# A change to a kernel

A Trainium2 kernel in Tile. Each change is traced through the code before it is run; then its result is given, and at the end why.

## The inputs

From the reference program:

~~~python
D_MODEL = 2048
BATCH = 1
SEQ = 256
DEPTH = 2
N_A_LAYERS = DEPTH // 2
N_B_LAYERS = DEPTH - N_A_LAYERS
EPS = 1e-6
GLA_HEADS = 4
GLA_KEY_DIM = D_MODEL // 2
GLA_VAL_DIM = D_MODEL
GLA_HEAD_K = GLA_KEY_DIM // GLA_HEADS
GLA_HEAD_V = GLA_VAL_DIM // GLA_HEADS
GLA_GATE_RANK = 16
GLA_GATE_NORMALIZER = 16.0
GLA_CHUNK = 64
MOBA_HEADS = 16
MOBA_HEAD_DIM = D_MODEL // MOBA_HEADS
MOBA_BLOCK = 256
MOBA_TOPK = 3
MOBA_Q_CHUNK = 32
REL_BUCKETS = 32
REL_MAX_DISTANCE = 128
FFN_HIDDEN = ((8 * D_MODEL // 3 + 255) // 256) * 256
CONV_WIDTH = 3
kernel_name = "yoco_gla_moba_convffn_t5bias"
_drawn_inputs = setup_inputs
def setup_inputs(seed: int = 0) -> dict:
    key = jax.random.key(seed)
    ks = jax.random.split(key, 21)
    f32 = jnp.float32
    def nrm(k, shape, scale):
        return jax.random.normal(k, shape, f32) * scale
    def gain(k, shape):
        return 1.0 + 0.02 * jax.random.normal(k, shape, f32)
    D, KD, VD, R = D_MODEL, GLA_KEY_DIM, GLA_VAL_DIM, GLA_GATE_RANK
    HD = MOBA_HEADS * MOBA_HEAD_DIM
    F = FFN_HIDDEN
    return {
        "x": nrm(ks[0], (BATCH, SEQ, D), 1.0),
        "gla_norm": gain(ks[1], (N_A_LAYERS, D)),
        "gla_w_in": nrm(ks[2], (N_A_LAYERS, D, 2 * KD + 2 * VD), D ** -0.5),
        "gla_gk_w1": nrm(ks[3], (N_A_LAYERS, D, R), D ** -0.5),
        "gla_gk_w2": nrm(ks[4], (N_A_LAYERS, R, KD), R ** -0.5),
        "gla_gk_b": nrm(ks[5], (N_A_LAYERS, KD), 0.1),
        "gla_o_norm": gain(ks[6], (N_A_LAYERS, GLA_HEAD_V)),
        "gla_w_out": nrm(ks[7], (N_A_LAYERS, VD, D), VD ** -0.5),
        "kv_norm": gain(ks[8], (D,)),
        "kv_w": nrm(ks[9], (D, 2 * HD), D ** -0.5),
        "k_norm_w": gain(ks[10], (MOBA_HEAD_DIM,)),
        "moba_norm": gain(ks[11], (N_B_LAYERS, D)),
        "moba_w_q": nrm(ks[12], (N_B_LAYERS, D, HD), D ** -0.5),
        "moba_q_norm": gain(ks[13], (N_B_LAYERS, MOBA_HEAD_DIM)),
        "moba_w_out": nrm(ks[14], (N_B_LAYERS, HD, D), HD ** -0.5),
        "rel_bias": nrm(ks[15], (REL_BUCKETS, MOBA_HEADS), 0.2),
        "ffn_norm": gain(ks[16], (DEPTH, D)),
        "ffn_w_up": nrm(ks[17], (DEPTH, D, 2 * F), D ** -0.5),
        "ffn_conv_w": nrm(ks[18], (DEPTH, CONV_WIDTH, 2 * F), CONV_WIDTH ** -0.5),
        "ffn_conv_b": nrm(ks[19], (DEPTH, 2 * F), 0.02),
        "ffn_w_down": nrm(ks[20], (DEPTH, F, D), F ** -0.5),
    }
def setup_inputs(seed=0):
    import zlib
    import numpy as np
    out = dict(_drawn_inputs(seed))
    spreads = {}
    factors = {'gla_o_norm': 4.389,
     'kv_norm': 8.0,
     'k_norm_w': 8.0,
     'moba_norm': 8.0,
     'moba_q_norm': 8.0,
     'ffn_norm': 3.051,
     'ffn_conv_b': 3.02,
     'rel_bias': 3.101}
    for name, (base, spread) in spreads.items():
        noise = np.random.default_rng([zlib.crc32(name.encode()), seed]).standard_normal(out[name].shape)
        drawn = base * np.exp(spread * noise) if base else spread * noise
        out[name] = __import__('jax').numpy.asarray(drawn.astype(out[name].dtype))
    for name, factor in factors.items():
        out[name] = (out[name] * factor).astype(out[name].dtype)
    return out
~~~

## The kernel

This version passes the check below. Parts that the changes do not touch are left out, as marked.

~~~python
import math
from contextlib import ExitStack, nullcontext
import concourse.bass as bass
import concourse.tile as tile
from concourse import mybir
from concourse._compat import with_exitstack
F32 = mybir.dt.float32
F32R = mybir.dt.float32r
I32 = mybir.dt.int32
AF = mybir.ActivationFunctionType
OP = mybir.AluOpType
AX = mybir.AxisListType
PSUM = bass.MemoryType.PSUM
DRAM = bass.MemoryType.DRAM
D = 2048
S = 256
KT = D // 128
NP = KT // 2
KD = 1024
VD = 2048
GH = 4
HV = VD // GH
MH = 16
F = 5632
FT = F // 128
EPS = 1e-6
NEG = -3.0e38
C_GN, C_KVN, C_MN, C_FN, C_ON, C_KN, C_QN, C_CW = 0, 16, 32, 48, 80, 84, 85, 86
C_CB = C_CW + 2 * 3 * 2 * FT
NC_COLS = C_CB + 2 * 2 * FT
def _order(text):
    return [(int(k.rstrip("+^")), k[len(k.rstrip("+^")):]) for k in text.split()]
LAG = 8
UP_LAG = (8, 11)
EARLY = (1, 3)
ASIDE = (5, 7, 9, 11, 13, 15, 16)
MADE = {5: 0, 17: (1, 4), 7: 1, 9: 2, 11: 3, 19: (4, 4), 13: 5, 15: 6, 16: 7, 12: 9, 14: 11, 10: 8, 8: 10, 18: 6, 6: 4}
FIRST = "0 1+ 2 3+ 4 5+ 7+ 6 9+ 11+ 8 13+ 15+ 10 16+ 17+ 18 19+ 12+ 14+ 20 21"
ORDERS = [[_order(FIRST), _order("0 2 4 6 1+ 3+ 5+ 7+ 9+ 11+ 13+ 18 15^ 14+ 16+ 17^ 19+ 12^ 10+ 8^ 20 21")],
          [_order(FIRST), _order("0 1+ 3+ 5+ 2 7+ 9+ 11+ 4 13^ 15+ 16+ 17^ 6+ 18^ 19+ 12^ 14+ 10^ 8+ 20 21")]]
def _tail(order):
    return min(3, len(order) - 1 - max(i for i, (_, seven) in enumerate(order) if seven))
class WeightStream:
    AHEAD = 2
    def __init__(self, tc, raw, parts):
        self.tc, self.nc, self.raw, self.parts = tc, tc.nc, raw, parts
        self.halves = []
        self.tiles, self.split = {}, {}
        self.n_dma = self.n_split = 0
        self.cuts, self.lead = {}, {}
        self.loads, self.holds, self.row = [], {}, None
        self.slot, self.first, self.x_low = None, None, None
    def _half(self, src, deep, far, home=""):
        self.halves.append((src, deep, far, home))
    @staticmethod
    def rows(w, g, c0, n=2048):
        return w[g, 128 * c0:128 * (c0 + n)].rearrange("(p c) -> p c", p=128)
    def add(self, w, g, cols, deep):
        for c0 in range(0, cols, 2048):
            n = min(2048, cols - c0)
            rows = self.rows(w, g, c0, n)
            for o in range(0, n, 1024):
                self._half(rows[:, o:o + 1024], deep, 7)
    def add_quads(self, w, g, order, parked):
        for i, (_, seven) in enumerate(order):
            rows = self.rows(w, g, 2048 * i)
            if seven:
                self._half(rows[:, 512:1024], True, 10)
                self._half(rows[:, 1024:2048], True, 10)
                for o in (0, 1024):
                    self._half(parked[g, i][:, o:o + 1024], True, 10, seven)
            else:
                for o in (0, 1024):
                    self._half(rows[:, o:o + 1024], True, 10)
    def buffer(self, name="wraw"):
        return self.raw.tile([128, 1024], F32, name=name, tag="half")
    def start(self, engine, dst, src):
        n = len(self.loads)
        with self.tc.issue_after(self.row) if self.row and n < 32 else nullcontext():
            d = engine.dma_start(dst, src)
        self.loads.append(d.ins)
        if engine is self.nc.sync:
            self.row = d.ins
        if n in self.holds:
            self.behind(d, self.holds[n])
        return d
    def behind(self, d, n):
        self.tc.add_manual_dep(d.ins, self.loads[n].name,
                               mybir.DependencyInfo(mybir.DependencyClass.Sync, mybir.DependencyReason.DATA))
    def _dma(self, upto):
        while self.n_dma < min(upto, len(self.halves)):
            n = self.n_dma
            src, _, _, home = self.halves[n]
            width = src.shape[1]
            t = self.slot([128, 1024], F32, "sums") if home == "^" else self.buffer("ahead" if home else "wraw")
            for a, b in self.cuts.get(n, ((0, width),)):
                self.load = self.start(self.nc.sync, t[:, a:b], src[:, a:b])
                for job in self.lead.get((n, a), ()):
                    job()
            self.tiles[n] = t[:, :width]
            self.n_dma += 1
    def prefetch(self, i):
        nc = self.nc
        while self.n_split < len(self.halves):
            n = self.n_split
            _, deep, far, _ = self.halves[n]
            if n > i + self.AHEAD + deep:
                break
            self._dma(n + 1)
            src = self.tiles.pop(n)
            hi = self.parts.tile([128, 1024], F32R, name="whi")
            lo = self.parts.tile([128, 1024], F32R, name="wlo")
            for a, b in ((0, 512), (512, 1024)) if n < 4 else ((0, src.shape[1]),):
                with self.tc.issue_after(self.first) if n + a else nullcontext():
                    self.high = nc.scalar.copy(hi[:, a:b], src[:, a:b])
                with nullcontext() if n + a else self.tc.issue_after(self.x_low):
                    self.low = nc.vector.tensor_sub(lo[:, a:b], src[:, a:b], hi[:, a:b].bitcast(F32))
            self.split[n] = (hi, lo)
            self.n_split += 1
            self._dma(n + 1 + far)
    def get(self, i, less=0):
        self.prefetch(i - less)
        return self.split.pop(i)
@with_exitstack
def trunk(ctx: ExitStack, tc: tile.TileContext, xT, cst, msk, w1p, w2a, w_k, w_qa, w_v2, w_v, w_gt, w_got2, w_got,
          w_up02, w_up0, w_dn0, w_kk, w_kv, w_mq2, w_mq, w_mot, w_up12, w_up1, w_dn1, rel, out):
    nc = tc.nc
    V, A, T = nc.vector, nc.scalar, nc.tensor
    keep = ctx.enter_context(tc.tile_pool(name="keep", bufs=1))
    big = ctx.enter_context(tc.tile_pool(name="big", bufs=32))
    raw = ctx.enter_context(tc.tile_pool(name="raw", bufs=10))
    parts = ctx.enter_context(tc.tile_pool(name="parts", bufs=4))
    tmp = ctx.enter_context(tc.tile_pool(name="tmp", bufs=6))
    small = ctx.enter_context(tc.tile_pool(name="small", bufs=2))
    acc_ps = ctx.enter_context(tc.tile_pool(name="acc_ps", bufs=3, space=PSUM))
    mis_ps = ctx.enter_context(tc.tile_pool(name="mis_ps", bufs=2, space=PSUM))
    dram = ctx.enter_context(tc.tile_pool(name="dram", bufs=1, space=DRAM))
    def slot(shape, dt, name):
        return big.tile(shape, dt, name=name, tag="slot")
    def temp(name, shape=(128, 2, S), dt=F32):
        return tmp.tile(list(shape), dt, name=name, tag="temp")
    def bank(name, shape):
        return mis_ps.tile(list(shape), F32, name=name, tag="bank")
    ws = WeightStream(tc, raw, parts)
    ahead = [[(g, i) for g, order in enumerate(orders) for i, (_, seven) in enumerate(order) if seven]
             for orders in ORDERS]
    parked = []
    for layer, todo in enumerate(ahead):
        t = dram.tile([len(todo), 128, 2048], F32, name=f"tsum{layer}")
        parked.append({at: t[n] for n, at in enumerate(todo)})
    plan = [(w_v2, 1, 16384), (w_k, 2, 8192), (w_qa, 2, 8192), (w_v, 2, 8192), (w_gt, 4, 8192), (w_got2, 1, 16384), (w_got, 2, 8192),
            (w_up02, 1, 16384), (w_up0, FT // 2 - 2, 8192), (w_dn0, 2, None),
            (w_mq2, 1, 16384), (w_mq, 2, 8192), (w_kk, 4, 8192), (w_kv, 4, 8192), (w_mot, 4, 8192),
            (w_up12, 1, 16384), (w_up1, FT // 2 - 2, 8192), (w_dn1, 2, None)]
    for w, groups, cols in plan:
        for g in range(groups):
            if cols:
                ws.add(w, g, cols, False)
            else:
                layer = int(w is w_dn1)
                ws.add_quads(w, g, ORDERS[layer][g], parked[layer])
    ws.slot = slot
    hs = [slot([128, 2, 2, S], F32, f"h{p}") for p in range(NP // 2)]
    h = [hs[p // 2][:, p % 2] for p in range(NP)]
    cs = keep.tile([128, NC_COLS], F32, name="cs")
    mk = keep.tile([128, 256], F32, name="mk")
    ones = keep.tile([128, 128], F32R, name="ones")
    one = keep.tile([128, 1], F32, name="one")
    kqw = keep.tile([128, 1], F32, name="kqw")
    mhalf = keep.tile([128, 8], F32, name="mhalf")
# ... lines 171 to 174 left out
    for _ in range(10):
        T.matmul(junk, ones, idle, start=True, stop=True)
    V.memset(one, 1.0)
    gn = keep.tile([128, KT], F32, name="gn")
    V.memset(mhalf, -0.5)
    def load_x(p):
        for i in range(2) if p == 0 else (slice(0, 2),):
            ws.start(nc.sync if p else A, h[p][:, i], xT[p].rearrange("a (b c) -> a b c", b=2)[:, i])
    ws.cuts = {n: ((0, 512), (512, 1024)) for n in range(2)}
    for p, at in ((0, (0, 0)), (1, (1, 512)), (2, (3, 0)), (3, (5, 0)), (4, (7, 0)), (5, (9, 0)), (6, (11, 0)),
                  (7, (13, 0))):
        ws.lead.setdefault(at, []).append(lambda p=p: load_x(p))
    w1f = slot([128, KT, 16], F32, "w1f")
    w2s = slot([17, KD], F32, "w2s")
    def load_rest():
        ws.holds.update((len(ws.loads) + i, 12) for i in range(4))
        ws.start(nc.sync, w1f.rearrange("a b c -> a (b c)"), w1p)
        ws.start(nc.sync, w2s, w2a)
        ws.start(nc.sync, cs, cst)
        ws.start(nc.sync, mk, msk)
    ws.lead[15, 0] = [load_rest]
    ws.lead[0, 0].append(lambda: nc.sync.dma_start(gn, cst[:, C_GN:C_GN + KT]))
    ws._dma(6)
    A.preload_act_table_set("natural_log_exp_and_others")
    ident = mk[:, 0:128]
    tri = mk[:, 128:256].bitcast(I32)
    def col(c):
        return gn[:, c - C_GN:c - C_GN + 1] if C_GN <= c < C_GN + KT else cs[:, c:c + 1]
    def make_xw(p, c, name):
        x = slot([128, 2, 2 * S], F32R, name)
        for i in range(2):
            n = col(c + 2 * p + i)
            if ws.x_low:
                hi = A.activation(x[:, i, :S], h[p][:, i, :], AF.Copy, scale=n)
                ws.first = ws.first or hi.ins
            else:
                V.tensor_scalar(x[:, i, :S], h[p][:, i, :], n, None, op0=OP.mult)
            low = V.scalar_tensor_tensor(x[:, i, S:], h[p][:, i, :], n, x[:, i, :S].bitcast(F32),
                                         op0=OP.mult, op1=OP.subtract)
            ws.x_low = ws.x_low or low.ins
        return x
    def add_squares(p, acc):
        if p == 0:
            A.activation(acc, h[p], AF.Square)
        else:
            sq = temp("hsq")
            A.activation(sq, h[p], AF.Square)
            V.tensor_add(acc, acc, sq)
    def rsqrt(dst, src, scale, shape):
        m = temp("rs_m", shape)
        V.tensor_scalar(m, src, scale, EPS, op0=OP.mult, op1=OP.add)
        y = temp("rs_y", shape)
        A.activation(y, m, AF.Ln)
        A.activation(y, y, AF.Exp, scale=-0.5)
        u = temp("rs_u", shape)
        A.activation(u, y, AF.Square)
        V.tensor_mul(u, u, m)
        V.tensor_scalar(u, u, -0.5, 1.5, op0=OP.mult, op1=OP.add)
        V.tensor_mul(dst, y, u)
    def spread_sum(ps, sq):
        halves_ = temp("sum_parts", dt=F32R)
        split(halves_[:, 0], halves_[:, 1], sq)
        for i in range(2):
            T.matmul(ps, ones, halves_[:, i], start=i == 0, stop=i == 1)
    def token_rstd(acc, columns):
        ps = bank("sum_h", (128, S + 2))
        V.tensor_add(acc[:, 0], acc[:, 0], acc[:, 1])
        spread_sum(ps[:, :S], acc[:, 0])
        n = S + 2 if columns else S
        if columns:
            sum_columns(ps[:, S:], acc)
        r = small.tile([128, S + 2], F32, name="rstd_h")
        rsqrt(r[:, :n], ps[:, :n], 1.0 / D, (128, n))
        return r[:, :S], r[:, S:]
    def sum_columns(ps, acc):
        for t in range(2):
            T.matmul(ps[:, t:t + 1], acc[:, 0, 128 * t:128 * t + 128], one, start=True, stop=True)
    def column_rstd(acc):
        ps = bank("sum_h", (128, 2))
        V.tensor_add(acc[:, 0], acc[:, 0], acc[:, 1])
        sum_columns(ps, acc)
        m, r = (small.tile([128, 2], F32, name=n) for n in ("mean_h", "col_h"))
        V.tensor_scalar(m, ps, 1.0 / D, EPS, op0=OP.mult, op1=OP.add)
        nc.gpsimd.tensor_tensor(r, m, mhalf[:, :2], op=OP.pow)
        return r
    cur = [0]
    later = []
    def after(steps, job):
        later.append((cur[0] + steps, job))
    def make_ahead(layer, w, steps):
        def work(at):
            two = [ws.buffer("ahead") for _ in range(2)]
            b12, b11, b22, b21 = (t[:, o:o + 512] for t in two for o in (0, 512))
            jobs = [lambda: V.tensor_sub(b22, b22, b12), lambda: V.tensor_sub(b12, b12, b11),
                    lambda: V.tensor_add(b11, b22, b11), lambda: V.tensor_sub(b21, b21, b11)]
            src = ws.rows(w, at[0], 2048 * at[1])
            for t, o in zip(two, (0, 1024)):
                with tc.issue_after(ws.load.ins):
                    nc.sync.dma_start(t, src[:, o:o + 1024])
            def turn(job):
                with tc.issue_after(ws.low.ins):
                    job()
            def store():
                for t, o in zip(two, (0, 1024)):
                    nc.gpsimd.dma_start(parked[layer][at][:, o:o + 1024], t)
            for i, job in enumerate(jobs):
                after(5 + i, lambda job=job: turn(job))
            after(8, store)
        for i, at in zip(steps, ahead[layer], strict=True):
            after(i, lambda at=at: work(at))
    def after_high():
        return tc.issue_after(ws.high.ins)
    def after_low():
        return tc.issue_after(ws.low.ins)
    def step(less=0):
        due = [job for at, job in later if at <= cur[0]]
        later[:] = [(at, job) for at, job in later if at > cur[0]]
        for job in due:
            job()
        halves_ = ws.get(cur[0], less)
        cur[0] += 1
        return halves_
    def gemm_tok(xs, groups=1):
        out_ = [acc_ps.tile([128, 2, 512], F32, name="acc") for _ in range(groups)]
        for q0 in range(0, KT, 2):
            for ps in out_:
                hi, lo = step()
                for ks in ((0,), (1,)) if cur[0] < 5 and groups > 1 else ((0, 1),):
                    tiles_ = [(q0 + k, t, k * 512) for k in ks for t in range(2)]
                    for x0 in (0, S):
                        for kt, t, c in tiles_:
                            T.matmul(ps[:, t, :], xs(kt)[:, x0 + 128 * t:x0 + 128 * t + 128], hi[:, c:c + 512],
                                     start=kt == 0 and x0 == 0, stop=False)
                    for kt, t, c in tiles_:
                        T.matmul(ps[:, t, :], xs(kt)[:, 128 * t:128 * t + 128], lo[:, c:c + 512],
                                 start=False, stop=kt == KT - 1)
        ws.prefetch(cur[0])
        return out_ if groups > 1 else out_[0]
    def square(y, x, spread=False):
        def row(m, copy):
            xs_ = x[32 * m:32 * m + 32].rearrange("a t (n c b) -> a n t c b", c=4, b=32)
            for c in range(4):
                copy(y[32 * c:32 * c + 32, :, :, 32 * m:32 * m + 32], xs_[:, :, :, c])
        def row_behind(m):
            with after_high():
                row(m, A.copy)
        for m in range(4):
            if spread:
                after(2 + m, lambda m=m: row_behind(m))
            else:
                row(m, nc.gpsimd.tensor_copy)
    def squares(name, xs):
        x, y = slot([128, 2, 512], F32, name + "T"), slot([128, 4, S], F32, name)
        for t in range(2):
            with after_low():
                V.transpose(x[:, t], xs[t])
        square(y.rearrange("p n (t s) -> p n t s", t=2), x, True)
        return y
    def rows(xs):
        return lambda kt: xs[kt // 2][:, kt % 2, :]
    def bc(r):
        return r[:, None, :S].to_broadcast([128, 2, S])
    def split(dst_hi, dst_lo, src):
        A.copy(dst_hi, src)
        V.tensor_sub(dst_lo, src, dst_hi.bitcast(F32))
    class Norm:
        def __init__(self, c, name, rows=True, columns=False):
            self.c, self.name, self.rows, self.columns, self.xs = c, name, rows, columns, {}
            self.acc = keep.tile([128, 2, S], F32, name="acc_sq", tag="acc_sq")
        def operand(self, p):
            self.xs[p] = make_xw(p, self.c, self.name)
        def feed(self, p):
            self.operand(p)
            add_squares(p, self.acc)
        def close(self):
            if self.rows:
                self.rstd, self.col = token_rstd(self.acc, self.columns)
            else:
                self.col = column_rstd(self.acc)
    make_ahead(0, w_dn0, [24 + 9 * i for i in range(len(ahead[0]))])
    nrm = Norm(C_GN, "xw", columns=True)
    for p in range(2):
        nrm.operand(p)
    for p in range(2, NP):
        after(2 * p - 3, lambda p=p: nrm.operand(p))
    for p in range(NP):
        after(8 + p, lambda p=p: first_squares(p))
    after(17, nrm.close)
    def first_squares(p):
        with tc.issue_after(ws.high.ins):
            add_squares(p, nrm.acc)
    xs = rows(nrm.xs)
    vg0 = [slot([128, 2, 512], F32R, f"vg0{hd}") for hd in range(GH)]
    vg1 = [slot([128, 2, 512], F32, f"vg1{i}") for i in range(2)]
    vg = [(vg0[hd], vg1[hd // 2][:, hd % 2, :]) for hd in range(GH)]
    def v_out(v, ps, n):
        r0, r1 = (n.col[:, t:t + 1] for t in range(2))
        A.activation(v[0][:, 0, :], ps[:, 0, :], AF.Copy, scale=r0)
        V.scalar_tensor_tensor(v[0][:, 1, :], ps[:, 0, :], r0, v[0][:, 0, :].bitcast(F32),
                               op0=OP.mult, op1=OP.subtract)
        A.activation(v[1], ps[:, 1, :], AF.Copy, scale=r1)
    def mix(out_, v, n, ph, pl, p1):
        vh, vl = v[0][:, 0, n:n + 128], v[0][:, 1, n:n + 128]
        T.matmul(out_, vh, ph, start=True, stop=False)
        T.matmul(out_, vh, pl, start=False, stop=False)
        T.matmul(out_, vl, ph, start=False, stop=False)
        T.matmul(out_[:, 128:], v[1][:, n:n + 128], p1, start=False, stop=True)
    w1s = [slot([128, 8, 128], F32R, f"w1s{i}") for i in range(2)]
    w2t = slot([81, KD], F32R, "w2t")
# ... lines 384 to 395 left out
    def gate_rank():
        zps = bank("z", (128, 512))
        for kt in range(KT):
            T.matmul(zps, w1s[kt // 8][:, kt % 8, :], xs(kt), start=kt == 0, stop=kt == KT - 1)
        zt, zl = temp("zt", (16, S)), temp("zl", (16, S))
        A.copy(zt, zps[:16, S:])
        A.copy(zl, zps[32:48, :S])
        V.tensor_add(zt, zt, zl)
        V.tensor_add(zt, zt, zps[:16, :S])
        V.tensor_mul(zaug[:16, :], zt, nrm.rstd[:16, :S])
        A.copy(zst[0:17], zaug)
        A.copy(zst[32:49], zaug)
        V.tensor_sub(zst[64:81], zaug, zst[0:17].bitcast(F32))
    def gate_logits(hd):
        gp = bank("gk", (128, 2, S))
        for i in range(2):
            T.matmul(gp[:, i, :], w2t[:, (2 * hd + i) * 128:(2 * hd + i + 1) * 128], zst,
                     start=True, stop=True)
        gp = gp.rearrange("p a b -> p (a b)")
        A.activation(la[hd // 2][:, hd % 2], gp, AF.Abs)
        A.activation(ng[hd // 2][:, hd % 2], gp, AF.Relu, scale=-1.0 / 16.0)
    def gate_decay(i):
        A.activation(la[i], la[i], AF.Exp, scale=-1.0)
        A.activation(la[i], la[i], AF.Ln, bias=1.0)
        V.scalar_tensor_tensor(la[i], la[i], -1.0 / 16.0, ng[i], op0=OP.mult, op1=OP.subtract)
        for j in range(2):
            V.tensor_tensor_scan(bt[i][:, j], smask, la[i][:, j], 0.0, OP.mult, OP.add)
    def gate_split():
        for i in range(2):
            split(w1s[i][:, :, :16], w1s[i][:, :, 32:48], w1f[:, 8 * i:8 * i + 8, :])
        A.copy(w2t[0:17], w2s)
        A.copy(w2t[64:81], w2s)
        V.tensor_sub(w2t[32:49], w2s, w2t[0:17].bitcast(F32))
    after(12, gate_split)
# ... lines 430 to 432 left out
    for i in range(2):
        after(24 + 3 * i, lambda i=i: gate_decay(i))
    for hd, ps in enumerate(gemm_tok(xs, 2)):
        after(2 * hd + 1, lambda hd=hd, ps=ps: v_out(vg[hd], ps, nrm))
    def chunks(t):
        return t.rearrange("p a (c j) -> p a c j", j=64)
    def tiles(t):
        return t.rearrange("p a (c j) -> p a c j", j=128)
    kie, qq, dec = [], [], []
    def turned(ps, name, scale):
        us = [temp(name, (128, 512)) for _ in range(2)]
        for t in range(2):
            with after_high():
                A.activation(us[t], ps[:, t, :], AF.Copy, scale=scale[:, t:t + 1])
        return squares(name, us)
    def key(hd, k):
        b = bcum[hd]
        d = small.tile([128, 2, 4], F32, name="dec", bufs=4)
# ... lines 451 to 453 left out
        qk = slot([128, 2, 2 * S], F32, "qq")
        eb = temp("eb")
        with after_high():
            A.activation(eb, b, AF.Exp, scale=-1.0)
        with after_low():
            V.tensor_mul(ke[:, :, :, 0, :], tiles(k), tiles(eb))
        A.copy(ke[:, :, :, 1, 64:], ke[:, :, :, 0, 64:])
        db = temp("db")
        V.tensor_sub(chunks(db), last.to_broadcast([128, 2, 4, 64]), chunks(b))
        A.activation(db, db, AF.Exp)
# ... lines 464 to 469 left out
    def key_turn(g, ps):
        y = turned(ps, "k", nrm.col)
        for i in range(2):
            after(LAG + i, lambda i=i: key(2 * g + i, y[:, 2 * i:2 * i + 2]))
    for g in range(2):
        ps = gemm_tok(xs)
        after(0, lambda g=g, ps=ps: key_turn(g, ps))
    att = slot([128, 2, 512], F32, "att")
# ... lines 478 to 481 left out
    def gla_scores(hd):
        ke, qk = kie[hd], qq[hd]
        sp = bank("sT", (128, 384))
        jobs = [(0, 64, lambda a: ke[:, a, 0, 0, :], 0), (64, 128, lambda a: ke[:, a, 0, 1, :], 64),
                (128, 256, lambda a: qk[:, a, 384:512], 256),
                (256, 320, lambda a: ke[:, a, 1, 0, :], 128), (320, 384, lambda a: ke[:, a, 1, 1, :], 192)]
        for c0, c1, lhs, q0 in jobs:
            for a in range(2):
                T.matmul(sp[:, c0:c1], lhs(a), qk[:, a, q0:q0 + c1 - c0], start=a == 0, stop=a == 1)
        at = att[:, hd % 2, :]
        for c0 in (0, 256):
            V.copy_predicated(at[:, c0:c0 + 128], tri, sp[:, c0:c0 + 128])
        A.copy(at[:, 128:256], sp[:, 128:256])
        split(attr[:, hd % 2, 0], attr[:, hd % 2, 1], at[:, 0:256])
    def gla_values(hd):
        at, v = att[:, hd % 2, :], vg[hd]
        o = slot([128, 4, S], F32, "o")
        sq = slot([128, 4, S], F32, "osq")
        for c in range(2):
            op = bank("oT", (128, 2, S))
            for i in range(2):
                n = (2 * c + i) * 128
                mix(op[:, i, :], v, n, attr[:, hd % 2, 0], attr[:, hd % 2, 1], at[:, 256:384])
            A.copy(o[:, 2 * c:2 * c + 2, :], op)
            A.activation(sq[:, 2 * c:2 * c + 2, :], op, AF.Square)
        V.tensor_add(sq[:, 0:2, :], sq[:, 0:2, :], sq[:, 2:4, :])
        V.tensor_add(sq[:, 0, :], sq[:, 0, :], sq[:, 1, :])
        heads[hd]["o"], heads[hd]["sq"] = o, sq
    def gla_norm(hd):
        sq = heads[hd].pop("sq")
        rp = bank("sum_o", (128, S))
        spread_sum(rp, sq[:, 0, :])
        r = rstd_o[:, hd, :]
        rsqrt(r, rp, 1.0 / HV, (128, S))
        heads[hd]["r"] = r
    def query(hd, q):
        eb = temp("eb")
        with after_high():
            A.activation(eb, bcum[hd], AF.Exp)
        qk = qq[hd]
        with after_low():
            V.tensor_mul(qk[:, :, :S], q, eb)
        A.copy(qk[:, :, 256:320], qk[:, :, 128:192])
        V.tensor_mul(qk[:, :, 320:384], qk[:, :, 192:256], dec[hd][:, :, 2:3].to_broadcast([128, 2, 64]))
        for lag, job in ((2, gla_scores), (9 if hd == 3 else 4, gla_values), (11 if hd == 3 else 6, gla_norm)):
            after(lag, lambda job=job, hd=hd: job(hd))
    qcol = small.tile([128, 2], F32, name="qcol", bufs=1)
    def query_turn(g, ps):
        if g == 0:
            V.tensor_scalar(qcol, nrm.col, 1.0 / 16.0, None, op0=OP.mult)
        y = turned(ps, "q", qcol)
        for i in range(2):
            after(LAG + i, lambda i=i: query(2 * g + i, y[:, 2 * i:2 * i + 2]))
    for g in range(2):
        ps = gemm_tok(xs)
        after(0, lambda g=g, ps=ps: query_turn(g, ps))
    for hd in (2, 3):
        ps = gemm_tok(xs)
        after(0, lambda hd=hd, ps=ps: v_out(vg[hd], ps, nrm))
    go = {}
    def gate_out(p, g):
        hd, c = p // 2, p % 2
        with after_low():
            V.tensor_mul(g, g, bc(heads[hd]["r"]))
        for i in range(2):
            V.scalar_tensor_tensor(g[:, i, :], heads[hd]["o"][:, 2 * c + i, :], col(C_ON + 2 * c + i),
                                   g[:, i, :], op0=OP.mult, op1=OP.mult)
        gx = slot([128, 2, 2 * S], F32R, "go")
        split(gx[:, :, :S], gx[:, :, S:], g)
        go[p] = gx
    def gate_turn(g, ps):
        us = [temp("g", (128, 512)) for _ in range(2)]
        for t in range(2):
            A.activation(us[t], ps[:, t, :], AF.Silu, scale=nrm.col[:, t:t + 1])
        y = squares("gate", us)
        for i in range(2):
            after(LAG + i, lambda i=i: gate_out(2 * g + i, y[:, 2 * i:2 * i + 2]))
    for g in range(4):
        ps = gemm_tok(xs)
        after(0, lambda g=g, ps=ps: gate_turn(g, ps))
    def project(xs, kts, norms, two):
        def join(p, y):
            with after_low():
                V.tensor_add(h[p], h[p], y)
            for n in norms:
                n.feed(p)
        def turn(g, ps):
            y = squares("out", [ps[:, t, :] for t in range(2)])
            for i in range(2):
                after(LAG + i, lambda i=i: join(2 * g + i, y[:, 2 * i:2 * i + 2]))
        for g, ps in enumerate(gemm_tok(xs, 2) if two else ()):
            after(3 * g, lambda g=g, ps=ps: turn(g, ps))
        for g in (2, 3) if two else range(4):
            ps = gemm_tok(xs)
            after(0, lambda g=g, ps=ps: turn(g, ps))
        for n in norms:
            after(LAG + 3, n.close)
    combos, rooms_of = {}, {}
    rooms = []
    aside = dram.tile([2, len(ASIDE), 128, 768], F32R, name="aside")
    def room(k, hid_k, kept):
        n = len(combos)
        if n % 4 < 3:
            rooms.append(slot([128, 4, 2, 128], F32R, "comb"))
            combos[k] = [(rooms[-1][:, f, 0], rooms[-1][:, f, 1]) for f in range(3)]
        else:
            combos[k] = [(c[:, 3, 0], c[:, 3, 1]) for c in rooms[-3:]]
        combos[k].append((hid_k[:, 0, 128:S], hid_k[:, 0, S + 128:]) if kept else
                         (rooms[-1][:, 3, 0], rooms[-1][:, 3, 1]))
        return rooms[-1] if n % 4 < 3 else None
    def sums(halves_):
        (a0, a1), (b0, b1) = halves_
        t = temp("comb", (128, 4, 128))
        V.tensor_add(t[:, 0], a1, b1)
        V.tensor_sub(t[:, 1], t[:, 0], a0)
        V.tensor_sub(t[:, 2], a0, a1)
        V.tensor_sub(t[:, 3], b0, t[:, 1])
        return t
    def combine(k, hid_k, halves_, kept=True):
        own = room(k, hid_k, kept) if k not in combos else rooms_of[k]
        t = sums(halves_)
        if own is not None and not kept:
            return split(own[:, :, 0], own[:, :, 1], t)
        if own is not None:
            split(own[:, 0:3, 0], own[:, 0:3, 1], t[:, 0:3])
        else:
            for f in range(3):
                split(*combos[k][f], t[:, f])
        split(*combos[k][3], t[:, 3])
    def put_aside(layer, k, hid_k, halves_):
        t = sums(halves_)
        c = slot([128, 3, 2, 128], F32R, "aside")
        split(c[:, :, 0], c[:, :, 1], t[:, 0:3])
        nc.gpsimd.dma_start(aside[layer, ASIDE.index(k)], c.rearrange("a b c d -> a (b c d)"))
        split(hid_k[:, 0, 128:S], hid_k[:, 0, S + 128:], t[:, 3])
    def take_back(layer, k, hid_k):
        own = room(k, hid_k, True)
        nc.gpsimd.dma_start(own[:, 0:3].rearrange("a b c d -> a (b c d)"), aside[layer, ASIDE.index(k)])
    def combine_parts(k, hid, kept):
        t = temp("whole")
        with tc.issue_after(ws.low.ins):
            V.tensor_add(t, hid[k][:, :, :S], hid[k][:, :, S:])
        combine(k, hid[k], [(t[:, i, :128], t[:, i, 128:]) for i in range(2)], kept)
    def ffn(layer, nrm, then):
        xs = rows(nrm.xs)
        hid = []
        combos.clear()
        cw = C_CW + layer * 3 * 2 * FT
        cb = C_CB + layer * 2 * FT
        def turn_up(g, ps):
            x = slot([128, 2, 512], F32, "uT")
            us = [temp("up", (128, 512)) for _ in range(2)]
            for t in range(2):
                with after_high():
                    A.activation(us[t], ps[:, t, :], AF.Copy, scale=nrm.col[:, t:t + 1])
                with after_low():
                    V.transpose(x[:, t], us[t])
            y = slot([128, 2, 2, S], F32, "up")
            square(y.rearrange("p j i (t s) -> p (j i) t s", t=2), x, g < 19)
            for jj in range(2):
                after(UP_LAG[jj], lambda jj=jj: conv(g, jj, y[:, jj]))
        def conv(g, jj, t):
            j = 2 * g + jj
            au = temp("au")
            for i in range(2):
                n = i * FT + j
                with after_high():
                    A.activation(au[:, i, :], t[:, i, :], AF.Identity, bias=col(cb + n),
                                 scale=col(cw + 2 * 2 * FT + n))
# ... lines 651 to 658 left out
        def gate(g, jj, au):
            with after_high():
                A.activation(au[:, 0, :], au[:, 0, :], AF.Silu)
            with after_low():
                V.tensor_mul(au[:, 0, :], au[:, 0, :], au[:, 1, :])
            if jj == 0:
                hid.append(slot([128, 2, 2 * S], F32R, "hid"))
            split(hid[g][:, jj, :S], hid[g][:, jj, S:], au[:, 0, :])
            whole[jj] = (au[:, 0, :128], au[:, 0, 128:])
            if jj and (g in EARLY or g in ASIDE):
                two = [whole[0], whole[1]]
                after(1, lambda: combine(g, hid[g], two) if g in EARLY else put_aside(layer, g, hid[g], two))
        whole = {}
        for g, ps in enumerate(gemm_tok(xs, 2)):
            after(7 * g, lambda g=g, ps=ps: turn_up(g, ps))
        for g in range(2, FT // 2):
            ps = gemm_tok(xs)
            after(max(8 - g // 2, 0), lambda g=g, ps=ps: turn_up(g, ps))
        then(hid)
    def down(layer, hid, ready, jobs):
        sevens = [{k for k, seven in order if seven} for order in ORDERS[layer]]
        done = set(EARLY)
        for b, order in enumerate(ORDERS[layer]):
            new = [k for k, seven in order if seven and k not in done]
            done |= set(new)
            todo = dict(jobs.get(b, {}))
            for k in MADE:
                if k not in new:
                    continue
                kept = k in sevens[-1]
# ... lines 689 to 695 left out
            low = acc_ps.tile([128, 2, 512], F32, name="acc")
# ... lines 697 to 702 left out
            def prods(*todo):
                w = step()
                for n, _, _ in todo:
                    if n not in p:
                        two = acc_ps.tile([128, 2, 512], F32, name="acc")
                        p.update({n: two[:, 0], {1: 6, 5: 7}[n]: two[:, 1]})
                for xi, wi in ((0, 0), (1, 0), (0, 1)):
                    for n, x, f in todo:
                        left[n] -= 1
                        T.matmul(p[n], x[xi], w[wi][:, 512 * f:512 * f + 512], start=n not in begun, stop=left[n] == 0)
                        begun.add(n)
            def part(k, i, t):
                x = hid[k][:, i, 128 * t:]
                return x[:, :128], x[:, S:S + 128]
            def comb(k, f):
                return combos[k][f]
            last = max(i for i, (k, seven) in enumerate(order) if seven)
            tail = [k for k, _ in order[len(order) - _tail(order):]]
            for i, (k, seven) in enumerate(order[:len(order) - len(tail)]):
                for job in todo.get(i, ()):
                    job()
# ... lines 724 to 732 left out
                if i == last:
                    sums = ready(b, p)
            for f, (n0, n1) in enumerate(((2, 4), (3, 8))):
                for i, k in enumerate(tail):
                    for job in todo.get((f, i), ()):
                        job()
                    prods(*((n, part(k, a, t), a) for a in range(2) for n, t in ((n0, 0), (n1, 1))))
                if f:
                    ws.prefetch(cur[0])
                sums(f, (n0, n1))
    def u_sums(p, r):
        u3 = temp("u3", (128, 512))
        if r is None:
            r = [temp(f"c{i}", (128, 512)) for i in (0, 1)] + [u3, temp("c3", (128, 512))]
            A.copy(r[0], p[1])
            V.tensor_add(r[1], r[0], p[6])
            V.tensor_add(u3, r[1], p[7])
            V.tensor_add(r[1], r[1], p[5])
            V.tensor_add(r[3], u3, p[5])
            return r
        u2 = temp("u2", (128, 512))
        A.copy(u2, p[1])
        V.tensor_add(r[0], r[0], p[1])
        V.tensor_add(u2, u2, p[6])
# ... lines 757 to 763 left out
    hscr = dram.tile([2, 128, D], F32, name="hscr")
    def turn_h(p):
        x = temp("hT", (128, 2, 8, 32))
        with tc.issue_after(ws.low.ins):
            V.transpose(x.rearrange("p i q b -> p (i q b)"), h[p].rearrange("p i s -> p (i s)"))
        to = hscr.rearrange("t (q a) d -> a (t q) d", a=32)
        for m in range(4):
            for i in range(2):
                c0 = 256 * p + 128 * i + 32 * m
                with tc.issue_after(ws.load.ins):
                    nc.sync.dma_start(to[:, :, c0:c0 + 32], x[32 * m:32 * m + 32, i])
    def last_down(hid):
        def ready(b, p):
            r = []
            for t in range(2):
                for c in range(2):
                    x = temp("res", (128, 512))
                    nc.gpsimd.dma_start(x, hscr[t, :, 1024 * b + 512 * c:1024 * b + 512 * c + 512])
                    r.append(x)
            u_sums(p, r)
            def end(c, ns):
                for t, n in enumerate(ns):
                    x = r[2 * t + c]
                    V.tensor_add(x, x, p[n])
                    c0 = 1024 * b + 512 * c
                    (A if n == 8 else nc.sync).dma_start(out[t, :, c0:c0 + 512], x)
            return end
        down(1, hid, ready, {})
    hspill = dram.tile([NP, 128, 2 * S], F32, name="hspill")
    def park(p):
        nc.gpsimd.dma_start(hspill[p], h[p].rearrange("a b c -> a (b c)"))
    def first_down(hid, nrm):
        rscr = dram.tile([4, 2, 2, 32, 4, 256], F32, name="rscr")
        sums_back = {}
        def ready(b, p):
            r = u_sums(p, None)
            def end(c, ns):
                for t, n in enumerate(ns):
                    V.tensor_add(r[2 * t + c], r[2 * t + c], p[n])
                xs = [temp("rT", (128, 512)) for _ in range(2)]
                for f in range(2):
                    for t in range(2):
# ... lines 806 to 814 left out
        def store(q, xs):
            for f in range(2):
                for m in range(4):
                    with tc.issue_after(ws.load.ins):
                        nc.sync.dma_start(rscr[q // 2, f, :, :, m].rearrange("c b x -> b c x"),
                                          xs[f][32 * m:32 * m + 32].rearrange("b (c x) -> b c x", c=2))
        def fetch(q):
            sums_back[q] = y = temp("rsum", (128, 512))
            with tc.issue_after(ws.load.ins):
                nc.sync.dma_start(y.rearrange("p (m x) -> p m x", m=4),
                                  rscr[q // 2, :, :, :, :, 128 * (q % 2):128 * (q % 2) + 128]
                                  .rearrange("f c b m x -> (f c b) m x"))
        def back(q):
            x = h[q].rearrange("p i (t m a) -> p (i t) m a", t=2, a=32)
            V.tensor_add(x, x, sums_back[q].rearrange("p (m f a) -> p f m a", m=4, a=32))
        def load_back(m):
            hs[m] = slot([128, 2, 2, S], F32, "h")
            for q in (2 * m, 2 * m + 1):
                h[q] = hs[m][:, q % 2]
                nc.gpsimd.dma_start(h[q], hspill[q].rearrange("a (b c) -> a b c", b=2))
# ... lines 835 to 839 left out
        def last_back(q):
            back(q)
            nrm.feed(q)
        down(0, hid, ready, {1: jobs})
        after(10, nrm.close)
    n_ffn = Norm(C_FN, "xw", rows=False)
    project(rows(go), KT, [n_ffn], True)
    for p in range(NP):
        after(6 + 2 * p, lambda p=p: park(p))
    n_q = Norm(C_MN, "xw", rows=False, columns=True)
    ffn(0, n_ffn, lambda hid: first_down(hid, n_q))
    with tc.issue_after(ws.low.ins):
        V.scalar_tensor_tensor(kqw, col(C_KN), 128.0 ** -0.5, col(C_QN), op0=OP.mult, op1=OP.mult)
    bias = []
    bscr = dram.tile([MH, 384], F32, name="bscr")
    def bias_rows():
        rl = small.tile([MH, 32], F32, name="rl", bufs=1)
        nc.gpsimd.dma_start(rl, rel)
        def rows_():
            brow = temp("brow", (MH, 384))
            nc.gpsimd.memset(brow, NEG)
            nc.gpsimd.tensor_copy(brow[:, 127:143], rl[:, 0:16])
            for bucket, d0, d1 in _buckets()[16:]:
                nc.gpsimd.tensor_copy(brow[:, 127 + d0:127 + d1], rl[:, bucket:bucket + 1].to_broadcast([MH, d1 - d0]))
            after(2, lambda: nc.gpsimd.dma_start(bscr, brow))
        after(3, rows_)
    def bias_tile(g):
        t = slot([128, 4, S], F32, "bias")
        s = bscr[:]
        nc.gpsimd.dma_start(t, bass.AP(tensor=s.tensor, offset=s.offset + 4 * g * 384,
                                       ap=[[1, 128], [384, 4], [1, S]]))
        bias.append(t)
    qkscr = dram.tile([8, 4, 32, 4, 256], F32, name="qkscr")
    turns = iter(range(8))
    def head_norm(ps, name):
# ... lines 875 to 882 left out
        ss = small.tile([128, 8], F32, name="ss")
# ... lines 884 to 886 left out
        rr, step = small.tile([128, 8], F32, name="rr"), small.tile([128, 8], F32, name="rstep")
        u = t_.rearrange("p c n t b -> p (n t) c b")
        def root():
            with after_high():
                if not qf[1:]:
                    A.preload_act_table_set("natural_log_exp_and_others")
                A.activation(rr, ss, AF.Ln)
                A.activation(rr, rr, AF.Exp, scale=-0.5)
        def scale():
            with after_low():
                V.scalar_tensor_tensor(step, rr, -0.5, rr, op0=OP.mult, op1=OP.mult)
                V.tensor_mul(step, step, ss)
                V.scalar_tensor_tensor(rr, step, 1.5, rr, op0=OP.add, op1=OP.mult)
                V.tensor_mul(u, u, rr[:, :, None, None].to_broadcast([128, 8, 4, 32]))
        def turn_squares():
            flat, x_ = t_.rearrange("p c n t b -> p (c n t b)"), x.rearrange("p c x -> p (c x)")
            for i in (0, 512):
                with after_low():
                    V.transpose(x_[:, i:i + 512], flat[:, i:i + 512])
        def store():
            for m in range(4):
                with tc.issue_after(ws.load.ins):
                    nc.sync.dma_start(qkscr[n, :, :, m].rearrange("c b x -> b c x"), x[32 * m:32 * m + 32])
        def load():
            with tc.issue_after(ws.load.ins):
                nc.sync.dma_start(y, qkscr[n].rearrange("c b m x -> (c b) (m x)"))
# ... lines 913 to 918 left out
    def tokens(x):
        return x.rearrange("p n (m i) -> p n m i", i=32)
    def query_part(y, c, whole, halves_):
        heads_ = y[:, 2 * c:2 * c + 2]
        hi, lo = halves_[:, :, 0, :], halves_[:, :, 1, :]
        with after_high():
            A.activation(tokens(whole[:, 2 * c:2 * c + 2, :]), heads_[:, :, 0], AF.Copy, scale=kqw)
            A.activation(tokens(hi), heads_[:, :, 1], AF.Copy, scale=kqw)
        with after_low():
            for i in range(2):
                a, b = (x[:, i].rearrange("p (m i) -> p m i", i=32) for x in (lo, hi.bitcast(F32)))
                V.scalar_tensor_tensor(a, heads_[:, i, 1], kqw, b, op0=OP.mult, op1=OP.subtract)
    def key_part(y, c, halves_):
        heads_ = y[:, 2 * c:2 * c + 2].rearrange("p n t m i -> p (n t) m i")
        hi, lo = (halves_[:, i].rearrange("p n (t m i) -> p (n t) m i", t=2, i=32) for i in range(2))
        with after_high():
            A.copy(hi, heads_)
        with after_low():
            V.tensor_sub(lo, heads_, hi.bitcast(F32))
    qf, kf, ox = [], [], []
    pts = [None] * MH
    p0s, p1s = [], []
    def softmax(hd):
        (q0, q1), (k0, k1) = qf[hd // 4], kf[hd // 4]
        q1, k1 = q1[hd // 2 % 2][:, hd % 2], k1[hd // 2 % 2][:, :, hd % 2]
        sp = bank("s", (128, 384))
        T.matmul(sp[:, 0:128].rearrange("p (m i) -> p m i", i=32), q0[:, hd % 4, :], k0[:, hd % 4, 0],
                 start=True, stop=True)
        for i, (a, b) in enumerate(((0, 0), (0, 1), (1, 0))):
            T.matmul(sp[:, 128:384], q1[:, a, :], k1[:, b, :], start=i == 0, stop=i == 2)
        s = temp("s", (128, 384))
        st = small.tile([128, 4], F32, name="st")
        bt = bias[hd // 4][:, hd % 4, :]
        for t, (c0, c1) in enumerate(((0, 128), (128, 384))):
            n = c1 - c0
            rev = bass.AP(tensor=bt.tensor, offset=bt.offset + n - 1, ap=[bt.ap[0], [-1, n]])
# ... lines 955 to 958 left out
        V.reciprocal(st[:, 2:4], st[:, 2:4])
        for t, (c0, c1) in enumerate(((0, 128), (128, 384))):
            V.tensor_scalar(s[:, c0:c1], s[:, c0:c1], st[:, 2 + t:3 + t], None, op0=OP.mult)
        pts[hd] = s
    turned = dram.tile([MH, 12, 32, 128], F32, name="turned")
    def turn(hd):
        t = slot([128, 2, 384], F32, "pT")
        with tc.issue_after(ws.low.ins):
            V.transpose(t[:, 0], pts[hd])
        to = turned[hd].rearrange("f b (m a) -> m b f a", a=32)
        for m in range(4):
            nc.gpsimd.dma_start(to[m], t[32 * m:32 * m + 32, 0].rearrange("b (f a) -> b f a", a=32))
        nc.gpsimd.dma_start(t[:, 1].rearrange("k (j q) -> k j q", j=3),
                            turned[hd].rearrange("(j f) b q -> (f b) j q", f=4))
        pts[hd] = t[:, 1]
    def weights(hd):
        tp = pts[hd]
        if hd % 8 == 0:
            p1s.append(slot([128, 8, 128], F32, "p1"))
        if hd % 2 == 0:
            p0s.append(slot([128, 2, 2, S], F32R, "p0"))
        with tc.issue_after(ws.high.ins):
            split(p0s[-1][:, hd % 2, 0], p0s[-1][:, hd % 2, 1], tp[:, :256])
            A.copy(p1s[-1][:, hd % 8], tp[:, 256:])
    def values(v, p):
        op = bank("o", (128, 2, S))
        for i in range(2):
            hd = 2 * p + i
            p0 = p0s[p][:, i]
            mix(op[:, i, :], v, (hd % 4) * 128, p0[:, 0], p0[:, 1], p1s[hd // 8][:, hd % 8])
        o = slot([128, 2, 2 * S], F32R, "ox")
        split(o[:, :, :S], o[:, :, S:], op)
        ox.append(o)
    xkv = []
    make_ahead(1, w_dn1, [6, 14, 22, *range(80, 123, 6), *range(128, 291, 9)])
    after(8, bias_rows)
    for g, at in enumerate((20, 21, 28, 29)):
        after(at, lambda g=g: bias_tile(g))
    for p in range(NP):
        after(26 + p, lambda p=p: xkv.append(make_xw(p, C_KVN, "xkv")))
    xs = rows(n_q.xs)
    q8 = []
    def query(g, ps):
        y = head_norm(ps, "q")
        if g % 2 == 0:
            q8.append(slot([128, 8, 128], F32, "q0"))
        q1 = slot([128, 4, 2, 128], F32R, "q1")
        f = (q8[-1][:, g % 2 * 4:g % 2 * 4 + 4], (q1[:, 0:2], q1[:, 2:4]))
        qf.append(f)
        for c in range(2):
            after(13 + c, lambda y=y, c=c, f=f: query_part(y, c, f[0], f[1][c]))
    for g, ps in enumerate(gemm_tok(xs, 2)):
        after(3 * g, lambda g=g, ps=ps: query(g, ps))
    for g in (2, 3):
        ps = gemm_tok(xs)
        after(0, lambda g=g, ps=ps: query(g, ps))
    xs = rows(xkv)
    for g in range(4):
        ps = gemm_tok(xs)
        y = head_norm(ps, "k")
        k1 = []
        kf.append((y, k1))
        for c in range(2):
            def part(y=y, c=c, k1=k1):
                k1.append(slot([128, 2, 2, S], F32R, f"k1{c}"))
                key_part(y, c, k1[c])
            after(13 + c, part)
        for i in range(4):
            after(17 + i, lambda i=i, g=g: softmax(4 * g + i))
            after(19 + i, lambda i=i, g=g: turn(4 * g + i))
            after(27 + i, lambda i=i, g=g: weights(4 * g + i))
    for g in range(4):
        ps = gemm_tok(xs)
        if g % 2 == 0:
            vm1 = slot([128, 2, 512], F32, "vm1")
        v = (slot([128, 2, 512], F32R, "vm0"), vm1[:, g % 2, :])
        v_out(v, ps, n_q)
        for c in range(2):
            after(2 + c, lambda v=v, p=2 * g + c: values(v, p))
    n_ffn = Norm(C_FN + KT, "xw", rows=False)
    project(rows(ox), KT, [n_ffn], False)
    for p in range(NP):
        after(9 + 10 * p, lambda p=p: turn_h(p))
    ffn(1, n_ffn, last_down)
def _chunks(w):
    import numpy as np
    g, _, n = w.shape
    full = n // 2048 * 2048
    body = w[:, :, :full].reshape(g, 128, full // 2048, 2048).transpose(0, 2, 1, 3).reshape(g, -1)
    return np.ascontiguousarray(np.concatenate([body, w[:, :, full:].reshape(g, -1)], axis=1))
def _groups(w, width):
    k, n = w.shape
    return _chunks(w.reshape(k // 128, 128, n // width, width).transpose(2, 1, 0, 3)
                   .reshape(n // width, 128, -1))
def _both_groups(w):
    k, _ = w.shape
    return _chunks(w.reshape(k // 256, 2, 128, 2, 512).transpose(2, 0, 3, 1, 4).reshape(1, 128, -1))
def _quads(w, orders):
# ... lines 1057 to 1060 left out
    rows_ = []
    for g, order in enumerate(orders):
        n_tail = _tail(order)
        body = np.concatenate([q[g][:, k][:, [1, 0, 2, 3] if seven else [0, 1, 2, 3]].reshape(128, -1)
# ... lines 1065 to 1069 left out
def _interleaved(w):
    k, n = w.shape
    return w.reshape(k, 2, n // 256, 128).transpose(0, 2, 1, 3).reshape(k, n)
def _buckets():
    import numpy as np
    d = np.arange(257)
    big = 16 + (np.log(np.maximum(d, 1).astype(np.float32) / np.float32(16))
                / np.float32(math.log(8.0)) * np.float32(16)).astype(np.int32)
    b = np.where(d < 16, d, np.minimum(big, 31)).tolist()
    starts = [d for d in range(257) if d in (0, 256) or b[d] != b[d - 1]]
    return [(b[d0], d0, d1) for d0, d1 in zip(starts, starts[1:])]
def kernel(**inputs):
# ... lines 1082 to 1085 left out
    def cols(v):
        return np.ascontiguousarray(v.reshape(-1, 128).T)
    def slab(t):
        return np.ascontiguousarray(t.reshape(NP, 2, 128, S).transpose(0, 2, 1, 3)).reshape(NP, 128, 2 * S)
# ... lines 1090 to 1097 left out
    arrays = {
        "xT": slab(np.ascontiguousarray(a["x"][0].T)),
        "cst": np.ascontiguousarray(cst),
        "msk": np.ascontiguousarray(msk),
        "w1p": np.ascontiguousarray(a["gla_gk_w1"][0].reshape(KT, 128, 16).transpose(1, 0, 2)).reshape(128, -1),
        "w2a": np.ascontiguousarray(np.concatenate([a["gla_gk_w2"][0], a["gla_gk_b"]], axis=0)),
        "w_k": _groups(win[:, KD:2 * KD], 512),
# ... lines 1105 to 1122 left out
    }
    nc = bacc.Bacc("TRN2", target_bir_lowering=False, num_devices=1, dynamic_dma_scratch_size=2048)
    args = [nc.dram_tensor(n, v.shape, mybir.dt.from_np(v.dtype), kind="ExternalInput").ap()
            for n, v in arrays.items()]
    args.append(nc.dram_tensor("out_0_dram", (2, 128, D), F32, kind="ExternalOutput").ap())
# ... lines 1128 to 1133 left out
~~~

## The check

Each version is built for the chip and then run in the instruction-level simulator with its race detector on. The run must end, and the outputs must be finite and agree with the reference within bounds. A version can fail by a data race, a semaphore race, a deadlock, NaN or inf, wrong values, a read of memory that it has not written, or a refusal by the build. The simulator fills memory that was never written with NaN and refuses most reads of bytes that still belong to an earlier tile. Tile gives a tile its slot at its first write; tiles of one tag take their slots in the order in which the code first writes them, while other ready work may be reordered; a deadlock over slots is found when the kernel is built. The race detector takes semaphore waits and drains, with what follows from them, as order. Queue order serves between TensorE's matmuls and transposes, except in the row-tile case below; on another engine it does not order a compute instruction's write after an earlier compute instruction's read, whatever the distance. It also counts as data races, when nothing orders them, two engines on one PSUM bank and 32-partition quadrant, reads included; two matmuls from different row tiles of one tiling mode into one bank and quadrant; and two Pool instructions in which different Q7 cores both read or both write the same 16 partitions, the cores being counted from each operand's start partition. A wait on an engine's compute instruction covers its earlier compute instructions. Most reads of SBUF or PSUM bytes last written under another tensor's name are refused, padding included.

## Change 1, to the kernel above

~~~diff
--- before.py
+++ after.py
@@ -294,6 +294,33 @@
         halves_ = ws.get(cur[0], less)
         cur[0] += 1
         return halves_
+    def gemm_rows(xs):
+        two = [acc_ps.tile([128, 2, 512], F32, name="acc") for _ in range(2)]
+        for q0 in range(0, KT, 2):
+            hi, lo = step()
+            for w, x0 in ((hi, 0), (hi, S), (lo, 0)):
+                for k in range(2):
+                    for t in range(2):
+                        for r, ps in enumerate(two):
+                            p, c = 64 * r, x0 + 128 * t
+                            T.matmul(ps[:, t, :], xs(q0 + k)[p:p + 64, c:c + 128], w[p:p + 64, 512 * k:512 * k + 512],
+                                     start=q0 + k + x0 == 0 and w is hi, stop=q0 + k == KT - 1 and w is lo)
+        ws.prefetch(cur[0])
+        return two
+    def gemm_pairs(xs):
+        ps = acc_ps.tile([128, 2, 512], F32, name="acc")
+        for q0 in range(0, KT, 2):
+            hi, lo = step()
+            tiles_ = [(q0 + k, t, k * 512) for k in range(2) for t in range(2)]
+            for kt, t, c in tiles_:
+                T.matmul(ps[:, t, :], xs(kt)[:, S + 128 * t:S + 128 * t + 128], hi[:, c:c + 512],
+                         start=kt == 0, stop=False)
+            for kt, t, c in tiles_:
+                for w in (hi, lo):
+                    T.matmul(ps[:, t, :], xs(kt)[:, 128 * t:128 * t + 128], w[:, c:c + 512],
+                             start=False, stop=kt == KT - 1 and w is lo)
+        ws.prefetch(cur[0])
+        return ps
     def gemm_tok(xs, groups=1):
         out_ = [acc_ps.tile([128, 2, 512], F32, name="acc") for _ in range(groups)]
         for q0 in range(0, KT, 2):
@@ -566,13 +593,19 @@
             for n in norms:
                 n.feed(p)
         def turn(g, ps):
-            y = squares("out", [ps[:, t, :] for t in range(2)])
+            us = [ps[:, t, :] for t in range(2)] if not isinstance(ps, list) else \
+                [temp("whole_out", (128, 512)) for _ in range(2)]
+            if isinstance(ps, list):
+                for t in range(2):
+                    A.copy(us[t], ps[0][:, t, :])
+                    V.tensor_add(us[t], us[t], ps[1][:, t, :])
+            y = squares("out", us)
             for i in range(2):
                 after(LAG + i, lambda i=i: join(2 * g + i, y[:, 2 * i:2 * i + 2]))
         for g, ps in enumerate(gemm_tok(xs, 2) if two else ()):
             after(3 * g, lambda g=g, ps=ps: turn(g, ps))
         for g in (2, 3) if two else range(4):
-            ps = gemm_tok(xs)
+            ps = (gemm_tok if two or g > 1 else (gemm_rows, gemm_pairs)[g])(xs)
             after(0, lambda g=g, ps=ps: turn(g, ps))
         for n in norms:
             after(LAG + 3, n.close)
~~~

### Trace

1. The diff, hunk by hunk.
- Hunk 1 adds `gemm_rows`: two `acc` tiles from `acc_ps` (bufs=3, shape [128, 2, 512] fp32), with matmuls on operand partitions 0:64 and 64:128. It also adds `gemm_pairs`: one `acc` tile, with the products of `gemm_tok` in another order.
- Hunk 2 lets `turn` take a list of two PSUM tiles. It copies the first into two `temp("whole_out", (128, 512))` tiles (tag "temp", bufs=6) and adds the second.
- Hunk 2 also picks `gemm_rows` for g=0 and `gemm_pairs` for g=1 when `two` is false.

2. Which call changes? `project(rows(go), KT, [n_ffn], True)` keeps `gemm_tok` throughout. Only `project(rows(ox), KT, [n_ffn], False)` takes the new paths. The operands are the `ox` tiles, [128, 2, 2·S] F32R, high part in columns 0:256 and low part in 256:512, written by `split` in `values`.

3. Does the weight stream stay aligned? Each `w_mot` group has 8192 columns, so 8 halves of 1024. Both functions call `step()` for q0 = 0, 2, ..., 14, eight times, then `ws.prefetch(cur[0])`. `cur` advances as before, so every `after` job is issued at its old step. The `cur[0] < 5 and groups > 1` branch of `gemm_tok` never applied here.

4. Are the `ox` entries there when read? For v-group 3, `values(v, 6)` and `values(v, 7)` are due 2 and 3 steps into g=0. `xs(q0 + k)` reads `ox[6]` at q0=12 (step 6) and `ox[7]` at q0=14 (step 7). Both are appended by then.

5. Products of `gemm_rows`. The passes are (hi, 0), (hi, S), (lo, 0), which give x_hi·w_hi, x_lo·w_hi and x_hi·w_lo. Columns: c = 0 or 128 for x0=0, and 256 or 384 for x0=256, ending at 512. The weight columns are 512k:512k+512. Tile r sums rows 64r..64r+63 of each K-tile, so the two tiles added give the full contraction. Only the fp32 summation order differs.

6. Flags in `gemm_rows`. `start=q0 + k + x0 == 0 and w is hi` holds only at q0=0, k=0, x0=0 in the first pass, once for each of the four (t, r) pairs, and that is the first matmul into each. At q0=0, k=0 in the lo pass, `w is hi` is false. A middle trip, q0=6, sets neither flag. `stop` holds at q0=14, k=1 in the lo pass, the last matmul of each pair. Can one start clear another group's bits? Each `ps[:, t, :]` is 512 fp32 values, one 2 KiB bank. The Trainium skill, "PSUM — Partial Sum Buffer", limits the clearing to the bank of the output. Four groups sit in four banks, so none disturbs another.

7. Do two row tiles write one bank inside `gemm_rows`? With `p = 64 * r` and `enumerate(two)`, rows 0:64 write only `two[0]` and rows 64:128 only `two[1]`. Both tiles are live from step 0 to `turn`, so they hold different slots and different banks. Within a bank every write comes from one row tile, where queue order serves.

8. Slot reuse across tilings. Name the accumulators of the v-groups V2 and V3. Three slots rotate: `two[0]` and `two[1]` take the two slots not held by V3, or V3's slot once `v_out` has read it. Every earlier owner of a slot was written by full-array matmuls and then read by ScalarE and VectorE in `v_out`. A tile is released only after all its accessors, so the 64-row writes come after those reads by semaphore. The same chain stands afterwards: `A.copy(us[t], ps[0]...)` and `V.tensor_add(..., ps[1]...)` read all four banks before g=2 or g=3 reuses them. No unordered pair remains.

9. Can three slots deadlock? `v_out(v, ps, n_q)` for V3 is issued before `project` and needs only V3, `vm0`, `vm1` and `n_q.col`. During g=0 at most V3, `two[0]` and `two[1]` are live, which is three. For g=1, `gemm_pairs` needs a third slot beside `two`, and V3's is free by then. `turn(0)` is issued at the first step of g=1 and depends only on the finished `two`. For g=2 a slot of `two` is free after `turn(0)`. The `values` matmuls use tag "bank" in `mis_ps`, a separate pool. PSUM stays at 3×2 + 2×1 = 8 banks.

10. Legality of the new matmuls. Both operands start at the same partition, 0 or 64, with 64 rows. The output starts at partition 0 with 128 partitions and 512 columns. The Trainium skill, "TensorE: Matmul & The Clock Gate", ties the row position to the operands' start partition at 0, 32, 64 or 96, which these meet. It speaks of float32r matmuls nowhere in connection with row tiles; the kernel's own `w2t` (81 rows, F32R) shows a contraction under 128 rows but only from partition 0. A float32r operand starting at partition 64 is the least settled point.

11. `gemm_pairs`. At q0=0 the first loop runs (kt, t) = (0,0), (0,1), (1,0), (1,1) with x_lo at `S + 128 * t` against `hi`. `start=kt == 0` marks the first write of each bank. The second loop adds x_hi·hi and x_hi·lo with `start=False`. At q0=14, `stop` falls on kt=15 with `lo`, last in each bank. All three products are present, on the full array.

12. The list branch of `turn`. `A.copy` writes all of `us[t]` under its own name before `V.tensor_add` reads it. The add has one PSUM input and one SBUF input, within the limit of one PSUM tensor input. ScalarE touches only banks of `ps[0]` and VectorE only banks of `ps[1]`, so no two engines meet in a bank. `V.transpose(x[:, t], xs[t])` now reads SBUF, as in `turned`. For g=1 to 3 `ps` is not a list and the old path runs.

13. Temp slots and queue order. The two `whole_out` tiles are 2 KiB per partition, the size of the default temp, so SBUF does not grow. At the first step of g=1, which temps are held long? Softmax for head 15 is issued 20 steps after the last k-group and its `s` is consumed by `turn` at 22, inside the 32 steps of the v-groups. `turn_h(0)` and `join` come 9 and 8 steps later. So two of six slots suffice, and `V.transpose` frees them at once. `after_low()` places the transposes behind a weight split traced earlier. That split needs a `parts` slot freed by matmuls of g=0, which do not depend on `turn(0)`, so no cycle forms. Parts of `softmax` and `head_norm` are left out and are not relied on.

14. Forecast. The sums, flags, slots and orderings all close, and no fault was found. The riskiest new access is the pair of row-tile matmul streams, closed by `for r, ps in enumerate(two)` with `p = 64 * r`, which gives each row tile its own banks. A build refusal of the float32r row tile is the remaining risk. The version should pass.

Verdict before the run: it passes the check (chance of passing: 80 in 100).

### Result

The version passed the check. It also gave the right result on a Trainium2 chip.

## Why change 1 passed

A near version failed with a data race:

~~~text
PsumBankConflict: PSUM bank conflict (core 0): PE WRITE(acc_12753) and the earlier PE WRITE(acc_12753) both use PSUM bank 5, partitions 0-31, and nothing orders them: the earlier instruction is PE instruction #6040 and engine PE is only synchronized with PE instructions through #5998. PSUM collision: two Tensor Engine matmuls from different row tiles (stationary operands at SBUF partitions 64 and 0, tiling mode 64x128) write the same PSUM bank quadrant (partitions 0-127 and 0-127) without ordering. The PE array runs different row tiles of one tiling mode concurrently; on trn2 this is NRT error 1004 (PSUM_COLLISION) at 4 or more fp32 columns per matmul and silently wrong sums at 1-2 columns.
[cut]
~~~

From that version to this one (the hunks that bear on the fault; one other is left out):

~~~diff
--- before.py
+++ after.py
@@ -296,16 +296,28 @@
         return halves_
     def gemm_rows(xs):
-        ps = acc_ps.tile([128, 2, 512], F32, name="acc")
+        two = [acc_ps.tile([128, 2, 512], F32, name="acc") for _ in range(2)]
         for q0 in range(0, KT, 2):
             hi, lo = step()
             for w, x0 in ((hi, 0), (hi, S), (lo, 0)):
                 for k in range(2):
-                    for turn in range(2):
-                        for r in range(2):
-                            t, p = (r + turn) % 2, 64 * r
-                            c = x0 + 128 * t
+                    for t in range(2):
+                        for r, ps in enumerate(two):
+                            p, c = 64 * r, x0 + 128 * t
                             T.matmul(ps[:, t, :], xs(q0 + k)[p:p + 64, c:c + 128], w[p:p + 64, 512 * k:512 * k + 512],
-                                     start=q0 + k + x0 + turn == 0 and w is hi,
-                                     stop=q0 + k == KT - 1 and turn == 1 and w is lo)
+                                     start=q0 + k + x0 == 0 and w is hi, stop=q0 + k == KT - 1 and w is lo)
+        ws.prefetch(cur[0])
+        return two
+    def gemm_pairs(xs):
+        ps = acc_ps.tile([128, 2, 512], F32, name="acc")
+        for q0 in range(0, KT, 2):
+            hi, lo = step()
+            tiles_ = [(q0 + k, t, k * 512) for k in range(2) for t in range(2)]
+            for kt, t, c in tiles_:
+                T.matmul(ps[:, t, :], xs(kt)[:, S + 128 * t:S + 128 * t + 128], hi[:, c:c + 512],
+                         start=kt == 0, stop=False)
+            for kt, t, c in tiles_:
+                for w in (hi, lo):
+                    T.matmul(ps[:, t, :], xs(kt)[:, 128 * t:128 * t + 128], w[:, c:c + 512],
+                             start=False, stop=kt == KT - 1 and w is lo)
         ws.prefetch(cur[0])
         return ps
@@ -582,5 +594,11 @@
                 n.feed(p)
         def turn(g, ps):
-            y = squares("out", [ps[:, t, :] for t in range(2)])
+            us = [ps[:, t, :] for t in range(2)] if not isinstance(ps, list) else \
+                [temp("whole_out", (128, 512)) for _ in range(2)]
+            if isinstance(ps, list):
+                for t in range(2):
+                    A.copy(us[t], ps[0][:, t, :])
+                    V.tensor_add(us[t], us[t], ps[1][:, t, :])
+            y = squares("out", us)
             for i in range(2):
                 after(LAG + i, lambda i=i: join(2 * g + i, y[:, 2 * i:2 * i + 2]))
~~~

The weak place is `gemm_rows`, whose matmuls alternate between operand partitions 0:64 and 64:128. The Trainium skill, "PSUM — Partial Sum Buffer", states the rule: different row tiles cannot access one bank at the same time, and software must keep them apart. The message agrees.

The near version has one `ps` and `t, p = (r + turn) % 2, 64 * r`. At turn 0, rows 64:128 write `ps[:, 1, :]` and rows 0:64 write `ps[:, 0, :]`; at turn 1 they swap. Each bank is thus written from both row tiles with queue order only. The message reports that: two writes of `acc_12753` into bank 5, stationary operands at partitions 64 and 0. It does not name which `t` that bank holds.

Here `for r, ps in enumerate(two)` with `p, c = 64 * r, x0 + 128 * t` binds each row tile to its own `acc` tile: two tiles of two 2 KiB banks, four banks, one row tile each. Both tiles stay live until `turn`, so they share no slot. The half sums meet afterwards in `A.copy(us[t], ps[0][:, t, :])` and `V.tensor_add(us[t], us[t], ps[1][:, t, :])`, each engine on its own tile. `gemm_pairs` uses all 128 rows, where queue order serves. The chip run gave the right result too.

The trace in hindsight. Step 7 decided it, by tying `p = 64 * r` to `enumerate(two)`.

Step 9 says "`turn(0)` is issued at the first step of g=1 and depends only on the finished `two`". It also needs two "temp" slots, two `slot` tiles in `squares`, and `after_low()`. Step 13 covers the temp slots and `after_low()`; the `slot` tiles are unchanged.

Step 10's doubt on a float32r operand at partition 64 is settled: it built and ran right on the chip. The slot questions of steps 8, 9 and 13 are settled as well. Step 13's count of free temp slots leaned on partly left-out `softmax` and `head_norm`. Step 13 also dates `turn_h(0)` wrongly: `after(9 + 10 * p, ...)` is called when `project` has returned, so `turn_h(0)` comes 33 steps after the first step of g=1, not 9; being later, it leaves the conclusion as it was. Step 8's "read by ScalarE and VectorE in `v_out`" fits only the v-groups; earlier `acc` tiles had other readers, such as `turn_up`, but each is likewise released only after all its accessors.

To carry over. When a change splits a contraction into 64-row tiles, list for each PSUM bank which row tiles write it. Unless a wait or an explicit drain orders the row tiles, each bank and quadrant should have one row tile of a tiling mode, with the partial sums added after evacuation.
